# A change to a kernel

A Trainium2 kernel in Tile. Each change is traced through the code before it is run; then its result is given, and at the end why.

## The inputs

From the reference program:

~~~python
D_MODEL = 1024
BATCH = 1
SEQ = 256
DEPTH = 2
N_MIXERS = 2
N_HEADS = 8
HEAD_DIM = D_MODEL // N_HEADS
DIFF_HALF = HEAD_DIM // 2
MOBA_BLOCK = 256
MOBA_TOPK = 3
Q_BLOCK = 128
D_FF = -(-8 * D_MODEL // (3 * 256)) * 256
N_BUCKETS = 32
MAX_EXACT = N_BUCKETS // 2
MAX_DISTANCE = 2048
N_MOBA_LAYERS = (DEPTH + 1) // 2
N_DIFF_LAYERS = DEPTH // 2
RMS_EPS = 1e-6
NEG_INF = -1e30
DEPTH_2 = 1
N_MIXERS_2 = 3
CONF_CONV_WIDTH = 31
POOL_WINDOWS = (2, 4, 8, 16)
POOL_GROUPS = len(POOL_WINDOWS)
POOL_GROUP_DIM = D_MODEL // POOL_GROUPS
SHORT_CONV_WIDTH = 3
FFN_CONV_WIDTH = 3
D_FF_2 = 2816
LN_EPS = 1e-5
N_A = (DEPTH_2 + N_MIXERS_2 - 1) // N_MIXERS_2
N_B = (DEPTH_2 + N_MIXERS_2 - 2) // N_MIXERS_2
N_C = (DEPTH_2 + N_MIXERS_2 - 3) // N_MIXERS_2
_drawn_inputs = setup_inputs
def setup_inputs(seed=0):
    out = dict(first_inputs(seed))
    for name, value in second_inputs(seed + 1).items():
        if name != "x":
            out[name + "_2"] = value
    return out
def setup_inputs(seed=0):
    import zlib
    import numpy as np
    out = dict(_drawn_inputs(seed))
    spreads = {}
    factors = {'mod_b_2': 2.814,
     'norm_pre_mix_2': 5.671,
     'norm_post_mix_2': 6.04,
     'norm_pre_ffn_2': 4.676,
     'norm_post_ffn_2': 6.213,
     'a_pw1_b_2': 8.0,
     'a_dw_b_2': 7.641,
     'a_ln_g_2': 5.156,
     'a_ln_b_2': 8.0,
     'a_pw2_b_2': 8.0,
     'f_dw_b_2': 8.0}
    for name, (base, spread) in spreads.items():
        noise = np.random.default_rng([zlib.crc32(name.encode()), seed]).standard_normal(out[name].shape)
        drawn = base * np.exp(spread * noise) if base else spread * noise
        out[name] = __import__('jax').numpy.asarray(drawn.astype(out[name].dtype))
    for name, factor in factors.items():
        out[name] = (out[name] * factor).astype(out[name].dtype)
    return out
~~~

## The kernel

This version passes the check below. Parts that the changes do not touch are left out, as marked.

~~~python
import math
from contextlib import ExitStack, nullcontext
import numpy as np
import concourse.bass as bass
import concourse.tile as tile
from concourse import mybir
from concourse.masks import make_identity
from concourse._compat import with_exitstack
F32 = mybir.dt.float32
F32R = mybir.dt.float32r
AF = mybir.ActivationFunctionType
ALU = mybir.AluOpType
PSUM = bass.MemoryType.PSUM
DRAM = bass.MemoryType.DRAM
P = 128
S = 256
D = 1024
NH = 8
DH = 128
FF = 2816
NK = D // P
EPS = 1e-6
LN_EPS = 1e-5
CW = 31
N_BUCKETS = 32
MAX_DISTANCE = 2048
BIG = 1e30
DVE_TILES = 2
PE_TILES = tuple(range(DVE_TILES, D // P))
UW = S + CW
TURN = (10, 11)
def bucket_rows():
    exact = N_BUCKETS // 2
    rel = np.maximum(255 - np.arange(384), 0)
    nf = np.maximum(rel, 1).astype(np.float32)
    large = exact + (np.log(nf / np.float32(exact)) / np.float32(math.log(MAX_DISTANCE / exact))
                     * np.float32(N_BUCKETS - exact)).astype(np.int32)
    large = np.minimum(large, N_BUCKETS - 1)
    b = np.where(rel < exact, rel, large)
    return (b[None, :] == np.arange(N_BUCKETS)[:, None]).astype(np.float32)
@with_exitstack
def net(ctx: ExitStack, tc: tile.TileContext, a, out):
    nc = tc.nc
    def pool(name, bufs, **kw):
        return ctx.enter_context(tc.tile_pool(name=name, bufs=bufs, **kw))
    one = pool("one", 1)
    rawp = pool("rawp", 4)
    hlp = pool("hlp", 8)
    coef = pool("coef", 3)
    two = pool("two", 2)
    work = pool("work", 10)
    small = pool("small", 4)
    big = pool("big", 1)
    acc = pool("acc", 4, space=PSUM)
    up = pool("up", 2, space=PSUM)
    tr = pool("tr", 2, space=PSUM)
    dram = pool("dram", 1, space=DRAM)
    newest = {}
    spare = ["v", "oh", "ol"]
    def load(parts):
        if spare:
            raw = big.tile([P, 2048], F32, name="raw0", tag=spare.pop())
        else:
            raw = rawp.tile([P, 2048], F32, name="raw")
        for dst, src in parts(raw):
            nc.sync.dma_start(dst, src)
        return raw
    def parked(*tags):
        rooms = []
        for tag in tags:
            if tag == "q":
                for _ in range(2):
                    t = two.tile([P, 1024], F32R, name="park", tag=tag)
                    rooms.append(t)
            else:
                t = big.tile([P, 2, 1024], F32R, name="park", tag=tag)
                rooms += [t[:, 0, :], t[:, 1, :]]
        return rooms
    def split(raw, blocks=False, rooms=None, after=None):
        pieces = []
        for j in range(2):
            r = raw[:, 1024 * j:1024 * j + 1024]
            if rooms:
                h, l = rooms[2 * j], rooms[2 * j + 1]
            else:
                h = hlp.tile([P, 1024], F32R, name="h")
                l = hlp.tile([P, 1024], F32R, name="l")
            if blocks:
                r = raw.rearrange("p (k n) -> p k n", k=8)[:, :, j * P:j * P + P]
                h, l = (t.rearrange("p (k n) -> p k n", k=8) for t in (h, l))
            with tc.issue_after(after) if after else nullcontext():
                newest["high"] = nc.scalar.activation(h, r, AF.Copy).ins
            for k in (slice(0, 4), slice(4, 8)) if blocks else (slice(0, 512), slice(512, 1024)):
                newest["split"] = nc.vector.tensor_sub(l[:, k], r[:, k], h[:, k].bitcast(F32)).ins
            pieces.append((h, l))
        return pieces
    def rows_load(w, k0, c0):
        return load(lambda raw: [(raw.rearrange("p (k n) -> p k n", k=2),
                                  w[k0 * P:k0 * P + 256, c0:c0 + 1024].rearrange("(k p) n -> p k n", p=P))])
    def rows_unit(w, k0, c0, rooms=None):
        return split(rows_load(w, k0, c0), rooms=rooms)
    def cols_unit(w, c):
        return split(load(lambda raw: [(raw.rearrange("p (k n) -> p k n", k=8),
                                        w[:, c:c + 256].rearrange("(k p) n -> p k n", p=P))]), blocks=True)
    def half_parts(w, q, cols):
        def parts(raw):
            v = raw.rearrange("p (k n) -> p k n", k=4)
            return [(v[:, :, i * 256:i * 256 + 256],
                     w[512 * q:512 * q + 512, c:c + 256].rearrange("(k p) n -> p k n", p=P))
                    for i, c in enumerate(cols)]
        return parts
    def half_split(raw, rooms=None):
        return [tuple(t.rearrange("p (k n) -> p k n", k=2) for t in hl) for hl in split(raw, rooms=rooms)]
    def half_unit(w, q, cols, rooms=None):
        return half_split(load(half_parts(w, q, cols)), rooms=rooms)
    later = []
    def mm3(ps, lh, ll, rh, rl, start, stop):
        nc.tensor.matmul(ps, lh, rh, start=start, stop=False, skip_group_check=True)
        nc.tensor.matmul(ps, lh, rl, start=False, stop=False, skip_group_check=True)
        last = nc.tensor.matmul(ps, ll, rh, start=False, stop=stop, skip_group_check=True).ins
        for job in later:
            job[0] -= 1
        while later and later[0][0] <= 0:
            with tc.issue_after(last):
                later.pop(0)[1]()
    def flush():
        while later:
            later.pop(0)[1]()
    ident = one.tile([P, P], F32, name="ident")
    make_identity(nc, ident)
    ones32 = one.tile([P, 32], F32, name="ones32")
    nc.vector.memset(ones32, 1.0)
    mhalf = one.tile([P, 2], F32, name="mhalf")
    nc.gpsimd.memset(mhalf, -0.5)
    x = one.tile([P, 2, D], F32, name="x")
    def silu_vec(src, name, queue):
        c = one.tile([P, 8], F32, name=name + "_v")
        queue.dma_start(c, src.rearrange("(p k) -> p k", p=P))
        cs = one.tile([P, 8], F32, name=name + "_s")
        return cs, lambda: nc.scalar.activation(cs, c, AF.Silu)
# ... lines 141 to 143 left out
    def halves(t):
        return [t[:, 0:512], t[:, 512:1024]]
    def bcast(vec):
        return bass.AP(tensor=vec.tensor, offset=vec.offset, ap=[[0, P], [1, D]])
    def bcast_coef(vec):
        t = coef.tile([P, D], F32, name="coef")
        nc.sync.dma_start(t, bcast(vec))
        return t
    scratch = dram.tile([18, D], F32, name="scratch")
    bquad = one.tile([P, 256], F32, name="bquad")
    gquad = one.tile([P, 256], F32, name="gquad")
    for t in (bquad, gquad):
        nc.gpsimd.memset(t, 0.0)
    def load_quad(vec, t, queue=nc.sync):
        queue.dma_start(t.rearrange("(g r) n -> g r n", r=32)[:, 0, :], vec.rearrange("(g n) -> g n", g=4))
        return t
    def mod_load(w, j, r):
        src = w[:, j * D:j * D + D].rearrange("(p k) n -> p k n", k=8)[:, 2 * r:2 * r + 2, :]
        return load(lambda raw: [(raw.rearrange("p (k n) -> p k n", k=2), src)])
    def mod_sum(w, j, c):
        t = None
        for r in range(4):
            raw = mod_load(w, j, r)
            for kk in range(2):
                k = 2 * r + kk
                src = raw[:, 1024 * kk:1024 * kk + 1024]
                if k == 0:
                    t = one.tile([P, D], F32, name="gemv")
# ... lines 172 to 176 left out
            yield t if r == 3 else None
    def mod_finish(row, j, g, slot):
        if g is not None:
            gq = load_quad(g, gquad)
            if j % 3 == 1:
                nc.vector.scalar_tensor_tensor(row, row, 1.0, gq, op0=ALU.add, op1=ALU.mult)
            else:
                nc.vector.tensor_mul(row, row, gq)
        nc.sync.dma_start(scratch[slot].rearrange("(g n) -> g n", g=4),
                          row.rearrange("(g r) n -> g r n", r=32)[:, 0, :])
    def mod_vector(w, b, j, g, slot, c):
        bq = load_quad(b[j * D:j * D + D], bquad)
        for t in mod_sum(w, j, c):
            if t is None:
                yield
        ps = tr.tile([P, 512], F32, name="tr")
        for q in range(4):
            nc.tensor.matmul(ps[32 * q:32 * q + 32, 0:256], ones32, t[:, 256 * q:256 * q + 256],
                             start=True, stop=True, tile_position=(0, 32 * q), skip_group_check=True)
        row = work.tile([P, 256], F32, name="row", tag="w")
        nc.vector.tensor_add(row, ps[:, 0:256], bq)
        mod_finish(row, j, g, slot)
        done.add(slot)
        yield
    jobs = []
    for layer in range(3):
# ... lines 203 to 209 left out
        for j in (1, 0, 2, 4, 3, 5):
            jobs.append((w, b, j, g_of[j], layer * 6 + j, c))
    done = set()
    def background():
        for job in jobs[2:]:
            w, b, j, g, slot, c = job
            yield from mod_vector(w, b, j, g, slot, c)
    bg = background()
    plan = {"left": 0, "slots": 0, "skip": 0}
    def bg_plan(steps, slots, skip=0):
        plan.update(left=steps, slots=slots, skip=skip)
    def bg_step():
        if plan["skip"]:
            plan["skip"] -= 1
            return
        if plan["slots"] <= 0:
            return
        n = -(-plan["left"] // plan["slots"])
        plan["slots"] -= 1
        plan["left"] -= n
        for _ in range(n):
            next(bg, None)
    def fetch(layer, j):
        slot = layer * 6 + j
        while slot not in done:
            next(bg)
        return bcast_coef(scratch[slot])
    def first_columns():
        rows = work.tile([24, P], F32, name="rowsm", tag="w")
        w, b, c = jobs[0][0], jobs[0][1], jobs[0][5]
        for i, v in enumerate((b[D:2 * D], b[0:D], jobs[0][3])):
            nc.scalar.dma_start(rows[8 * i:8 * i + 8, :], v.rearrange("(k p) -> k p", p=P))
        ps = tr.tile([P, 512], F32, name="tr")
        nc.tensor.transpose(ps[:, 0:24], rows, ident[:24, :24])
        col = one.tile([P, 3, 8], F32, name="mcol")
        nc.vector.tensor_copy(col.rearrange("p i k -> p (i k)"), ps[:, 0:24])
        nc.vector.tensor_scalar(col[:, 0, :], col[:, 0, :], 1.0, None, op0=ALU.add)
        return col
    def first_rows():
        for h in range(2):
            nc.sync.dma_start(x[:, h, :], a["x"][0, h * P:h * P + P, :])
        for h in range(2):
            ss = small.tile([P, 2], F32, name="ss")
# ... lines 253 to 256 left out
            for n in range(2):
                t = two.tile([P, 512], F32, name="hn")
                nc.vector.tensor_scalar(t, src[n], r, None, op0=ALU.mult)
                ps = tr.tile([P, 512], F32, name="tr")
# ... lines 261 to 265 left out
    def first_load(t):
        w = jobs[0][0]
        tiles = []
        for i in range(4):
            m = rawp.tile([P, 2, 2, 512], F32, name="raw")
            for n, j in enumerate((1, 0)):
                nc.sync.dma_start(m[:, :, n], w[:, j * D + 512 * t:j * D + 512 * t + 512].rearrange(
                    "(p r) n -> p r n", r=8)[:, 2 * i:2 * i + 2, :])
            tiles.append(m)
        return tiles
    def first_tiles(T, t, rows, col):
        c = jobs[0][5]
        g = one.tile([P, 2, 2, 256], F32, name="fgem", tag="gemv")
        if t == 0:
            ps = tr.tile([P, 512], F32, name="tr")
# ... lines 281 to 287 left out
            ps = tr.tile([P, 512], F32, name="tr")
# ... lines 289 to 291 left out
        else:
# ... lines 293 to 298 left out
            ps = tr.tile([P, 512], F32, name="tr")
# ... lines 300 to 304 left out
        m = small.tile([P, 2, 4], F32, name="fcols")
# ... lines 306 to 309 left out
        for b in range(4):
            k = k0 + b
            v = work.tile([P, S], F32, name="fv", tag="w")
# ... lines 313 to 315 left out
    def first_project(w):
        T = new_T("t")
        col = first_columns()
        turned = first_rows()
        vals = [[acc.tile([P, 512], F32, name="acc") for _ in range(2)] for _ in range(2)]
        qk = [up.tile([P, 512], F32, name="up") for _ in range(2)]
        vw, qw = {}, {}
        def load_v(u):
            vw[u] = rows_unit(w, 2 * u, 2 * D)
        def load_qk(u):
            qw[u] = half_unit(w, u, (0, D))
        def values(k):
            wh, wl = vw[k // 2][k % 2]
            for h in range(2):
                for n in range(2):
                    sl = slice(512 * n, 512 * n + 512)
                    mm3(vals[h][n], *tok(T, k, h), wh[:, sl], wl[:, sl], k == 0, k == NK - 1)
        def heads(k):
            wh, wl = (t[:, k % 2, :] for t in qw[k // 4][k // 2 % 2])
            for i in range(2):
                for b in range(2):
                    sl = slice(256 * i + 128 * b, 256 * i + 128 * b + 128)
                    mm3(qk[i][:, 256 * b:256 * b + 256], wh[:, sl], wl[:, sl], T[0][:, k, :], T[1][:, k, :],
                        k == 0 and b == 0, k == NK - 1)
        rows = first_load(0)
        raw = [rows_load(w, 0, 2 * D), rows_load(w, 2, 2 * D)]
# ... lines 342 to 361 left out
    nb = big.tile([P, NH, S], F32, name="nb")
    def bias_tiles():
        st = hlp.tile([P, 1024], F32, name="stage", tag="h")
# ... lines 365 to 368 left out
        ps = tr.tile([P, 512], F32, name="tr")
# ... lines 370 to 372 left out
        d = dram.tile([NH, 384], F32, name="biasrows")
        nc.gpsimd.dma_start(d, u)
        tps = []
        for i in range(2):
            tp = hlp.tile([P, 1024], F32, name="toep", tag="l")
# ... lines 378 to 382 left out
        for i, tp in enumerate(tps):
            for j in range(2):
                ps = tr.tile([P, 512], F32, name="tr")
# ... lines 386 to 390 left out
    nlam = one.tile([P, 1], F32, name="nlam")
    def lam_col():
        v = a["diff_lambda"][0]
        t = work.tile([P, 4, 64], F32, name="lamv", tag="w")
        nc.gpsimd.dma_start(t, bass.AP(tensor=v.tensor, offset=v.offset, ap=[[0, P], [64, 4], [1, 64]]))
        e = small.tile([P, 2], F32, name="lame")
        j = work.tile([P, 64], F32, name="lamj", tag="w")
        for i in range(2):
            nc.vector.scalar_tensor_tensor(j, t[:, 2 * i, :], 1.0, t[:, 2 * i + 1, :], op0=ALU.mult, op1=ALU.mult,
                                           accum_out=e[:, i:i + 1])
        ex = small.tile([P, 2], F32, name="lamx")
        nc.scalar.activation(ex, e, AF.Exp)
        df = small.tile([P, 1], F32, name="lamd")
        nc.vector.tensor_sub(df, ex[:, 1:2], ex[:, 0:1])
        nc.vector.tensor_scalar(nlam, df, -lam_init, None, op0=ALU.add)
    vcol = one.tile([P, 41], F32, name="vcol")
    fcol = one.tile([P, 4, 44], F32, name="fcol")
    dcol = one.tile([P, DVE_TILES, CW], F32, name="dcol")
    def columns():
        r1 = two.tile([41, P], F32, name="rowsa", tag="kk")
        at = 0
# ... lines 412 to 415 left out
        ps = tr.tile([P, 512], F32, name="tr")
        nc.tensor.transpose(ps[:, :41], r1, ident[:41, :41])
        nc.vector.tensor_copy(vcol, ps[:, :41])
        nc.vector.tensor_scalar(vcol[:, 40:41], vcol[:, 40:41], 1.0 - lam_init, None, op0=ALU.mult)
        for i in range(4):
            rf = two.tile([44, P], F32, name="rowsf", tag="kk")
            v = a["f_dw_b_2"][0] if i == 3 else a["f_dw_w_2"][0, i]
            nc.sync.dma_start(rf, v.rearrange("(k p) -> k p", p=P))
            ps = tr.tile([P, 512], F32, name="tr")
            nc.tensor.transpose(ps[:, :44], rf, ident[:44, :44])
            nc.vector.tensor_copy(fcol[:, i, :], ps[:, :44])
        rd = two.tile([CW, DVE_TILES * P], F32, name="rowsd", tag="kk")
        nc.sync.dma_start(rd, a["a_dw_w_2"][0, :, 0:DVE_TILES * P])
        ps = tr.tile([P, 512], F32, name="tr")
        for t in range(DVE_TILES):
            nc.tensor.transpose(ps[:, t * CW:t * CW + CW], rd[:, t * P:t * P + P], ident[:CW, :CW])
        nc.vector.tensor_copy(dcol.rearrange("p t k -> p (t k)"), ps[:, :DVE_TILES * CW])
    sel = one.tile([P, 32], F32, name="sel")
    taps = one.tile([P, 8, 32], F32, name="taps")
    conv_lhs = {}
    def conv_taps():
        w = a["a_dw_w_2"][0]
        for j in range(4):
            rows = slice(32 * j, 32 * j + 32)
            nc.vector.tensor_copy(sel[rows, :], ident[rows, rows])
        for i in range(2):
            r = work.tile([P, 4, 32], F32, name="tapr", tag="w")
            if i == 1:
                nc.vector.memset(r[96:128, 3, :], 0.0)
            for q in range(4):
                m = 4 * i + q
                n = min(4, CW - 4 * m)
                nc.sync.dma_start(r[32 * q:32 * q + 32, 0:n, :],
                                  bass.AP(tensor=w.tensor, offset=w.offset + 4 * m * D, ap=[[32, 32], [D, n], [1, 32]]))
            ps = tr.tile([P, 512], F32, name="tr")
            nc.tensor.transpose(ps[:, 0:P], r.rearrange("p j c -> p (j c)"), ident)
            nc.vector.tensor_copy(taps[:, 4 * i:4 * i + 4, :].rearrange("p m t -> p (m t)"), ps[:, 0:P])
    def conv_weights(ts):
        for t in ts:
            i = PE_TILES.index(t)
            if i < 4:
                if i % 2 == 0:
                    base = big.tile([P, 2, 8, 4, 32], F32, name="dwl", tag=("oh", "ol")[i // 2])
                d = base[:, i % 2]
            elif i == 4:
                d = one.tile([P, 8, 4, 32], F32, name="dwl4", tag="gemv")
            else:
                d = coef.tile([P, 8, 4, 32], F32, name="dwl5", tag="coef")
            for m in range(8):
                nc.vector.tensor_tensor(d[:, m], taps[:, m, 4 * t:4 * t + 4].unsqueeze(2).to_broadcast([P, 4, 32]),
                                        sel[:, None, :].to_broadcast([P, 4, 32]), op=ALU.mult)
            conv_lhs[t] = d
    b_pw1, b_dw, ln_g, ln_b, subg = (vcol[:, i:j] for i, j in ((0, 16), (16, 24), (24, 32), (32, 40), (40, 41)))
    def squares(ss, i, src):
        junk = one.tile([P, 512], mybir.dt.bfloat16, name="junk")
        nc.scalar.activation(junk, src, AF.Square, scale=1.0 / 32, accum_out=ss[:, i:i + 1])
    def rstd_of(ss):
        v = small.tile([P, 1], F32, name="var")
        nc.gpsimd.tensor_scalar(v, ss[:, 0:1], ss[:, 1:2], EPS, op0=ALU.add, op1=ALU.add)
        r = small.tile([P, 1], F32, name="rstd")
        nc.gpsimd.tensor_tensor(r, v, mhalf[:, 0:1], op=ALU.pow)
        return r
    def scaled(src, by, tag="hn"):
        ss = small.tile([P, 2], F32, name="ss")
        ts = []
        for n in range(2):
            squares(ss, n, src[n])
            t = two.tile([P, 512], F32, name="hn", tag=tag)
            nc.vector.tensor_mul(t, src[n], by[n])
            ts.append(t)
        return ts, rstd_of(ss)
    def residual(h, ys, gate):
        flush()
        ts, r = scaled(ys, halves(gate))
        for n in range(2):
            sl = slice(512 * n, 512 * n + 512)
            nc.vector.scalar_tensor_tensor(x[:, h, sl], ts[n], r, x[:, h, sl], op0=ALU.mult, op1=ALU.add)
    def new_T(name):
        th = big.tile([P, NK, S], F32R, name=name + "h")
        tl = big.tile([P, NK, S], F32R, name=name + "l")
        return th, tl
    def norm_T(h, scale, shift, T):
        ts, r = scaled(halves(x[:, h, :]), scale)
        for n, t in enumerate(ts):
            nc.vector.scalar_tensor_tensor(t, t, r, shift[n], op0=ALU.mult, op1=ALU.add)
        def turn(n, t):
            ps = tr.tile([P, 512], F32, name="tr")
            for q in range(4):
                nc.tensor.transpose(ps[:, q * P:q * P + P], t[:, q * P:q * P + P], ident)
            v = ps.rearrange("p (k n) -> p k n", k=4)
            dst = [u[:, 4 * n:4 * n + 4, h * P:h * P + P] for u in T]
            nc.scalar.activation(dst[0], v, AF.Copy)
            nc.vector.tensor_sub(dst[1], v, dst[0].bitcast(F32))
        for n, t in enumerate(ts):
            later.append([TURN[h] + n, lambda n=n, t=t: turn(n, t)])
    def tok(T, k, h):
        return [t[:, k, h * P:h * P + P] for t in T]
    def rows_matmul(ps, T, unit, k0, h, nk, ns=(0, 1)):
        last = k0 + 2 == nk
        order = [(i, n) for n in ns for i in range(2)] if last else [(i, n) for i in range(2) for n in ns]
        for i, n in order:
            lh, ll = tok(T, k0 + i, h)
            wh, wl = unit[i]
            sl = slice(512 * n, 512 * n + 512)
            mm3(ps[n], lh, ll, wh[:, sl], wl[:, sl], k0 + i == 0, k0 + i == nk - 1)
    def project(T, w, c0, tags=(), between=None, early=0):
        ps = [[acc.tile([P, 512], F32, name="acc") for _ in range(2)] for _ in range(2)]
        units = []
        for u in range(4):
            units.append(rows_unit(w, 2 * u, c0, parked(*tags) if u == 0 else None))
            bg_step()
            if u == 3:
                for e in range(early):
                    rows_matmul(ps[1], T, units[e], 2 * e, 1, NK)
                    between(3 + e)
            rows_matmul(ps[0], T, units[u], 2 * u, 0, NK)
            if between and u < 3:
                between(u)
        yield 0, ps[0]
        for n in range(2):
            for u in range(early, 4):
                rows_matmul(ps[1], T, units[u], 2 * u, 1, NK, (n,))
        yield 1, ps[1]
    def cols_matmul(ps, T, unit, between=None):
        for b, (wh, wl) in enumerate(unit):
            for k in range(NK):
                mm3(ps[:, b, :], wh[:, k, :], wl[:, k, :], T[0][:, k, :], T[1][:, k, :], k == 0, k == NK - 1)
            if between:
                between()
    def lead(T, w, cols, count):
        units, tiles = [], []
        def half(j, h):
            ps = up.tile([P, 512], F32, name="up")
            for i, (wh, wl) in enumerate(units[j]):
                for kk in range(2):
                    k = 2 * i + kk
                    lh, ll = tok(T, k, h)
                    mm3(ps, lh, ll, wh[:, kk, :], wl[:, kk, :], k == 0, k == NK - 1)
            nc.scalar.activation(tiles[j][:, h, :], ps, AF.Copy)
        for j in range(count):
            units.append([pc for q in range(2) for pc in half_unit(
                w, q, [c + 256 * j for c in cols], parked("v", "nb") if j == q == 0 else None)])
            t = two.tile([P, 2, 512], F32, name="led", tag="q")
            tiles.append(t)
            half(j, 0)
        for j in range(count):
            half(j, 1)
            for b in range(2):
                ps = tr.tile([P, 512], F32, name="tr")
                for i in range(2):
                    for h in range(2):
                        c0 = 256 * i + 128 * b
                        nc.tensor.transpose(ps[:, 256 * i + 128 * h:256 * i + 128 * h + 128],
                                            tiles[j][:, h, c0:c0 + 128], ident)
                yield ps.rearrange("p (b n) -> p b n", b=2)
    def col_blocks(T, w, cols, n, count=2):
        yield from lead(T, w, cols, count)
        for j in range(count, n // 2):
            units = [cols_unit(w, c + 256 * j) for c in cols]
            for b in range(2):
                ps = up.tile([P, 512], F32, name="up")
                pv = ps.rearrange("p (b n) -> p b n", b=2)
                cols_matmul(pv, T, [u[b] for u in units])
                yield pv
    def block(diff, i, blk, q, kk, v, T):
        n = blk + 1
        nk = P * n
        qs = slice(blk * P, blk * P + P)
        nc2 = 2 if diff else 1
        ps = [up.tile([P, 512], F32, name="up") for _ in range(nc2)]
        mn = small.tile([P, nc2, 2], F32, name="mn")
        sm = small.tile([P, nc2, 2], F32, name="sm")
        for b in range(2):
            for c in range(nc2):
                rows = slice(64 * c, 64 * c + 64) if diff else slice(0, P)
                nc.tensor.matmul(ps[c][:, 256 * b:256 * b + nk], q[rows, b, qs], kk[rows, b, 0:nk], start=True,
                                 stop=True, skip_group_check=True)
        e = {}
        for b in range(2):
            for c in range(nc2):
                s = e[b, c] = work.tile([P, nk], F32, name="sc", tag="w")
# ... lines 597 to 600 left out
        r = small.tile([P, nc2, 2], F32, name="rs")
        nc.vector.reciprocal(r, sm)
        if diff:
            rl = small.tile([P, 2], F32, name="rl")
            nc.vector.scalar_tensor_tensor(rl, r[:, 1, :], nlam, sm[:, 0, :], op0=ALU.mult, op1=ALU.mult)
        for b in range(2):
            if diff:
                nc.vector.scalar_tensor_tensor(e[b, 0], e[b, 1], rl[:, b:b + 1], e[b, 0], op0=ALU.mult, op1=ALU.add)
            else:
                nc.vector.tensor_scalar(e[b, 0], e[b, 0], r[:, 0, b:b + 1], None, op0=ALU.mult)
        if i < 3:
            yield
        yield
        pt = tr.tile([P, 512], F32, name="tr")
        for b in range(2):
            for k in range(n):
                nc.tensor.transpose(pt[:, (n * b + k) * P:(n * b + k) * P + P], e[b, 0][:, k * P:k * P + P], ident)
        et = two.tile([P, 2, n, P], F32, name="et", tag="hn")
        nc.scalar.activation(et.rearrange("p b k n -> p (b k n)"), pt[:, 0:2 * nk], AF.Copy)
        yield
        roomy = 2 * i + blk < 5
        po = acc.tile([P, 512], F32, name="acc") if roomy else tr.tile([P, 512], F32, name="tr")
        for b in range(2):
            vs = slice((2 * i + b) * DH, (2 * i + b) * DH + DH)
            for k in range(n):
                lr = (v[:, k, vs], et[:, b, k, :])
                nc.tensor.matmul(po[:, b * P:b * P + P], *(lr[::-1] if diff else lr), start=k == 0, stop=k == blk,
                                 skip_group_check=True)
        pv, pn = (po[:, j:j + 256].rearrange("p (b n) -> p b n", b=2) for j in (0, 256))
        dst = [t[:, 2 * i:2 * i + 2, qs] for t in T]
        if not diff:
            nc.scalar.activation(dst[0], pv, AF.Copy)
            nc.vector.tensor_sub(dst[1], pv, dst[0].bitcast(F32))
            return
        ss = small.tile([P, 2], F32, name="oss")
        junk = one.tile([P, 512], mybir.dt.bfloat16, name="junk")
        for b in range(2):
            nc.scalar.activation(junk[:, 0:128], pv[:, b, :], AF.Square, scale=r[:, 0, b:b + 1],
                                 accum_out=ss[:, b:b + 1])
        var = small.tile([P, 2], F32, name="ovar")
        nc.gpsimd.tensor_scalar(var, ss, 1.0 / DH, EPS, op0=ALU.mult, op1=ALU.add)
        rn = small.tile([P, 2], F32, name="orstd")
        nc.gpsimd.tensor_tensor(rn, var, mhalf, op=ALU.pow)
        o = work.tile([P, 2, P], F32, name="on", tag="w")
        for b in range(2):
            nc.vector.tensor_scalar(o[:, b, :], pv[:, b, :], r[:, 0, b:b + 1], rn[:, b:b + 1], op0=ALU.mult,
                                    op1=ALU.mult)
        if roomy:
            yield
        yield
        for b in range(2):
            nc.tensor.transpose(pn[:, b, :], o[:, b, :], ident)
        nc.scalar.activation(dst[0], pn, AF.Identity, scale=subg)
        nc.vector.scalar_tensor_tensor(dst[1], pn, subg, dst[0].bitcast(F32), op0=ALU.mult, op1=ALU.subtract)
    def attention(diff, T, w_qkv, w_o, first):
        v = big.tile([P, 2, D], F32, name="v")
        pairs = []
        scale = -float(DH // (2 if diff else 1)) ** -0.5
        def pair(pq, pk):
            q = two.tile([P, 2, S], F32, name="q")
            nc.scalar.activation(q, pq.rearrange("p (b n) -> p b n", b=2), AF.Copy, scale=scale)
            yield
            kk = two.tile([P, 2, S], F32, name="kk")
            nc.scalar.activation(kk, pk.rearrange("p (b n) -> p b n", b=2), AF.Copy)
            pairs.append((q, kk))
        if first:
            T, qk, vals = first_project(w_qkv)
            for h, ps in enumerate(vals):
                for n in range(2):
                    nc.scalar.activation(v[:, h, 512 * n:512 * n + 512], ps[n], AF.Copy)
            for _ in pair(*qk):
                pass
            next(bias)
            lam_col()
        else:
            for h, ps in project(T, w_qkv, 2 * D, ("oh", "ol")):
                for n in range(2):
                    nc.scalar.activation(v[:, h, 512 * n:512 * n + 512], ps[n], AF.Copy)
        O = new_T("o")
        flight, waiting = [], []
        def step(new):
            if new and waiting:
                flight.append(waiting.pop(0))
            for g in flight[::-1]:
                if next(g, flight) is flight:
                    flight.remove(g)
        turns = [0]
        def slot():
            turns[0] += 1
            step(turns[0] % 2)
        def heads(i):
            q, kk = pairs[i]
            for blk in range(2):
                waiting.append(block(diff, i, blk, q, kk, v, O))
        if first:
            heads(0)
        for i in range(len(pairs), 4):
            pq = acc.tile([P, 512], F32, name="acc")
            cols_matmul(pq.rearrange("p (b n) -> p b n", b=2), T, cols_unit(w_qkv, 256 * i), slot)
            bg_step()
            pk = acc.tile([P, 512], F32, name="acc")
# ... lines 702 to 708 left out
        def between(u):
            step(True)
            while u == 3 and (waiting or flight):
                step(True)
        yield from project(O, w_o, 0, (), between, 1)
    def swiglu(T, w_in, w_out, hooks):
        NCH = FF // 256
        LAG = 2
        ups, ms, hid, downs = {}, {}, {}, {}
        banks = [[acc.tile([P, 512], F32, name="acc") for _ in range(2)] for _ in range(2)]
        def up_load(j):
            ups[j] = [pc for q in range(2) for pc in half_unit(w_in, q, [256 * j, FF + 256 * j],
                                                               parked("v", "q") if j == q == 0 else None)]
        def up_half(j, h):
            ps = up.tile([P, 512], F32, name="up")
            for i, (wh, wl) in enumerate(ups[j]):
                for kk in range(2):
                    k = 2 * i + kk
                    lh, ll = tok(T, k, h)
                    mm3(ps, lh, ll, wh[:, kk, :], wl[:, kk, :], k == 0, k == NK - 1)
            ms[j, h] = gated(ps)
        def gated(ps):
            g = work.tile([P, 256], F32, name="sg", tag="w")
            nc.scalar.activation(g, ps[:, 0:256], AF.Silu)
            m = work.tile([P, 256], F32, name="m", tag="w")
            nc.vector.tensor_mul(m, g, ps[:, 256:512])
            return m
        def parts(v, shape, room=None):
            mh, ml = room or [work.tile(shape, F32R, name=n, tag="w") for n in ("mh", "ml")]
            nc.scalar.activation(mh, v, AF.Copy)
            nc.vector.tensor_sub(ml, v, mh.bitcast(F32))
            return mh, ml
        def turn(j, h):
            m = ms.pop((j, h))
            ps = tr.tile([P, 512], F32, name="tr")
            for i in range(2):
                nc.tensor.transpose(ps[:, i * P:i * P + P], m[:, i * P:i * P + P], ident)
            m = parts(ps[:, 0:256].rearrange("p (b n) -> p b n", b=2), [P, 2, P])
            for b in range(2):
                hid[2 * j + b, h] = [t[:, b, :] for t in m]
        def up_cols(j):
            units = [cols_unit(w_in, c + 256 * j) for c in (0, FF)]
            kept = two.tile([P, 2, 2, S], F32R, name="kept", tag="q") if j >= NCH - 2 else None
            for b in range(2):
                ps = up.tile([P, 512], F32, name="up")
                cols_matmul(ps.rearrange("p (b n) -> p b n", b=2), T, [u[b] for u in units])
                m = parts(gated(ps), [P, S], kept and [kept[:, b, i] for i in range(2)])
                for h in range(2):
                    hid[2 * j + b, h] = [t[:, h * P:h * P + P] for t in m]
        def down_half(j, h, ns=(0, 1)):
            for n in ns:
                sl = slice(512 * n, 512 * n + 512)
                for b, (wh, wl) in enumerate(downs[j]):
                    mm3(banks[h][n], *hid[2 * j + b, h], wh[:, sl], wl[:, sl],
                        j == 0 and b == 0, j == NCH - 1 and b == 1)
        for j in range(LAG):
            up_load(j)
# ... lines 766 to 790 left out
    def conformer(T, w1, w2, b2):
        lw = conv_lhs
        ud = dram.tile([D, UW], F32, name="ud")
        us = {}
        z = None
        for t, pv in enumerate(col_blocks(T, w1, [0, D], NK)):
            if t == 0:
                z = big.tile([P, NK, S], F32, name="z", tag="nb")
            if t == 4:
                conv_weights(PE_TILES[4:])
            sg = work.tile([P, S], F32, name="sg", tag="w")
            nc.scalar.activation(sg, pv[:, 1, :], AF.Sigmoid, bias=b_pw1[:, 8 + t:9 + t])
            if t in PE_TILES:
                u = two.tile([P, UW], F32, name="up", tag="kk")
            else:
                if not us:
                    ub = big.tile([P, DVE_TILES, UW], F32, name="ud", tag="v")
# ... lines 808 to 814 left out
        def conv_dve(ts):
            for t in ts:
                nc.scalar.activation(z[:, t, :], us[t][:, 0:S], AF.Identity, scale=dcol[:, t, 0:1],
                                     bias=b_dw[:, t:t + 1])
            for i in range(1, CW):
                for t in ts:
                    nc.vector.scalar_tensor_tensor(z[:, t, :], us[t][:, i:i + S], dcol[:, t, i:i + 1], z[:, t, :],
                                                   op0=ALU.mult, op1=ALU.add)
        ends = {}
        def conv_pe(t, h):
            ur = hlp.tile([P, 4, P + 28], F32, name="ur", tag="hl"[t % 2])
# ... lines 826 to 829 left out
            ps = acc.tile([P, 512], F32, name="acc")
# ... lines 831 to 836 left out
        G = new_T("t")
        def ln_stats(h):
            hs = slice(h * P, h * P + P)
            pss = []
            st = small.tile([P, 2, 6], F32, name="bst")
            for n in range(2):
                ps = tr.tile([P, 512], F32, name="tr")
# ... lines 844 to 848 left out
            mv = small.tile([P, 2], F32, name="bmv")
            nc.vector.bn_aggr(mv, st)
            var = small.tile([P, 1], F32, name="var")
            nc.gpsimd.tensor_scalar(var, mv[:, 1:2], LN_EPS, None, op0=ALU.add)
            r = small.tile([P, 1], F32, name="rstd")
            nc.gpsimd.tensor_tensor(r, var, mhalf[:, 0:1], op=ALU.pow)
            ts = []
            for n in range(2):
                t = two.tile([P, 512], F32, name="hn")
                nc.vector.tensor_scalar(t, pss[n], mv[:, 0:1], r, op0=ALU.subtract, op1=ALU.mult)
                ts.append(t)
            return ts
        def ln_apply(h, ts):
            hs = slice(h * P, h * P + P)
            for n, t in enumerate(ts):
                ps = up.tile([P, 512], F32, name="up")
                sv = two.tile([P, 4, P], F32, name="sv", tag="kk")
                for q in range(4):
                    nc.tensor.transpose(ps[:, q * P:q * P + P], t[:, q * P:q * P + P], ident)
                for q in range(4):
                    k = 4 * n + q
                    nc.scalar.activation(sv[:, q, :], ps[:, q * P:q * P + P], AF.Silu, scale=ln_g[:, k:k + 1],
                                         bias=ln_b[:, k:k + 1])
                dst = [g[:, 4 * n:4 * n + 4, hs] for g in G]
                nc.scalar.activation(dst[0], sv, AF.Copy)
                nc.vector.tensor_sub(dst[1], sv, dst[0].bitcast(F32))
        conv_dve(range(DVE_TILES))
        for t in PE_TILES:
# ... lines 877 to 884 left out
        def between(u):
            if u == 0:
                ts.extend(ln_stats(1))
            elif u == 2:
                ln_apply(1, ts)
        bb = two.tile([P, D], F32, name="bb", tag="q")
        nc.sync.dma_start(bb, bcast(b2))
        for h, ps in project(G, w2, 0, (), between):
            ys = []
            for n in range(2):
                y = two.tile([P, 512], F32, name="y", tag="kk")
# ... lines 896 to 898 left out
    def conv_ffn(T, w_up, w_down):
        NT = FF // P
        banks = [[acc.tile([P, 512], F32, name="acc") for _ in range(2)] for _ in range(2)]
        hid, downs = {}, {}
        blocks = col_blocks(T, w_up, [0, FF], NT)
        def up_tile(t):
            pv = next(blocks)
            zz = two.tile([P, 2, S], F32, name="zz", tag="q")
            for b in range(2):
                f = b * 22 + t
                nc.scalar.activation(zz[:, b, :], pv[:, b, :], AF.Identity, scale=fcol[:, 2, f:f + 1],
                                     bias=fcol[:, 3, f:f + 1])
                for i in range(2):
                    lag = 2 - i
                    nc.vector.scalar_tensor_tensor(zz[:, b, lag:], pv[:, b, 0:S - lag], fcol[:, i, f:f + 1],
                                                   zz[:, b, lag:], op0=ALU.mult, op1=ALU.add)
            g = work.tile([P, 256], F32, name="sg", tag="w")
            nc.scalar.activation(g, zz[:, 0, :], AF.Silu)
            m = work.tile([P, 256], F32, name="m", tag="w")
            nc.vector.tensor_mul(m, g, zz[:, 1, :])
            mh = work.tile([P, S], F32R, name="mh", tag="w")
            ml = work.tile([P, S], F32R, name="ml", tag="w")
            nc.scalar.activation(mh, m, AF.Copy)
            nc.vector.tensor_sub(ml, m, mh.bitcast(F32))
            hid[t] = (mh, ml)
        def down_half(t, h, ns=(0, 1)):
            mh, ml = (m[:, h * P:h * P + P] for m in hid[t])
            wh, wl = downs[t // 2][t % 2]
            for n in ns:
                sl = slice(512 * n, 512 * n + 512)
                mm3(banks[h][n], mh, ml, wh[:, sl], wl[:, sl], t == 0, t == NT - 1)
        late = []
        LAG = 2
        for t in range(NT + LAG):
            if t < NT:
                up_tile(t)
                bg_step()
            d = t - LAG
            if d >= 0:
                if d % 2 == 0:
                    downs[d // 2] = rows_unit(w_down, d, 0)
                down_half(d, 0)
                if d < NT - 4:
                    down_half(d, 1)
                else:
                    late.append(d)
        yield 0, banks[0]
        for n in range(2):
            for d in late:
                down_half(d, 1, (n,))
        yield 1, banks[1]
    T = None
    bias = bias_tiles()
    hooks = ({4: columns, 6: conv_taps}, {5: lambda: conv_weights(PE_TILES[0:2]), 7: lambda: conv_weights(PE_TILES[2:4])})
    stages = []
    for layer in range(2):
        w_qkv, w_o = ((a["moba_w_qkv"][0], a["moba_w_o"][0]), (a["diff_w_qkv"][0], a["diff_w_o"][0]))[layer]
        stages.append((layer, 2, lambda T, l=layer, q=w_qkv, o=w_o: attention(l == 1, T, q, o, l == 0)))
        stages.append((layer, 5, lambda T, l=layer: swiglu(T, a["ffn_w_in"][l], a["ffn_w_out"][l], hooks[l])))
    stages.append((2, 2, lambda T: conformer(T, a["a_pw1_w_2"][0], a["a_pw2_w_2"][0], a["a_pw2_b_2"][0])))
    stages.append((2, 5, lambda T: conv_ffn(T, a["f_up_w_2"][0], a["f_down_w_2"][0])))
    plans = ((12, 6, 0), (16, 17), (12, 12), (20, 17), (0, 0), (4, 4, 4))
    for i, (layer, gate, run) in enumerate(stages):
        bg_plan(*plans[i])
        for h, ys in run(T):
            if h == 0:
                g = fetch(layer, gate)
                if i + 1 < len(stages):
                    l2, j2 = (layer, 3) if gate == 2 else (layer + 1, 0)
                    scale, shift = halves(fetch(l2, j2 + 1)), halves(fetch(l2, j2))
                    T = new_T("o" if i == 4 else "t")
# ... lines 970 to 976 left out
_INS = ["x", "c", "rel_bias", "ada_w", "ada_b", "norm_g", "moba_w_qkv", "moba_w_o", "diff_w_qkv", "diff_w_o",
# ... lines 978 to 980 left out
def kernel(**inputs):
    import concourse.bacc as _bacc
    from concourse.bass_utils import run_bass_kernel_spmd as _run
    nc = _bacc.Bacc("TRN2", target_bir_lowering=False, num_devices=1)
    arrays, aps = {}, {}
    host = {n: np.ascontiguousarray(inputs[n]) for n in _INS}
    host["hot"] = bucket_rows()
    host["flip"] = np.ascontiguousarray(np.eye(P, dtype=np.float32)[::-1])
    for n, v in host.items():
        arrays[f"in_{n}_dram"] = v
        aps[n] = nc.dram_tensor(f"in_{n}_dram", v.shape, mybir.dt.from_np(v.dtype), kind="ExternalInput").ap()
    out = nc.dram_tensor("out_0_dram", (1, S, D), F32, kind="ExternalOutput").ap()
# ... lines 993 to 997 left out
~~~

## The check

Each version is built for the chip and then run in the instruction-level simulator with its race detector on. The run must end, and the outputs must be finite and agree with the reference within bounds. A version can fail by a data race, a semaphore race, a deadlock, NaN or inf, wrong values, a read of memory that it has not written, or a refusal by the build. The simulator fills memory that was never written with NaN and refuses most reads of bytes that still belong to an earlier tile. Tile gives a tile its slot at its first write; tiles of one tag take their slots in the order in which the code first writes them, while other ready work may be reordered; a deadlock over slots is found when the kernel is built.

## Change 1, to the kernel above

~~~diff
--- before.py
+++ after.py
@@ -56,10 +56,12 @@
     tr = pool("tr", 2, space=PSUM)
     dram = pool("dram", 1, space=DRAM)
     newest = {}
-    spare = ["v", "oh", "ol"]
+    raw0 = big.tile([P, 2048], F32, name="raw0", tag="v")
+    raws = big.tile([P, 2, 2048], F32, name="raws", tag="o")
+    spare = [raw0, raws[:, 0, :], raws[:, 1, :]]
     def load(parts):
         if spare:
-            raw = big.tile([P, 2048], F32, name="raw0", tag=spare.pop())
+            raw = spare.pop()
         else:
             raw = rawp.tile([P, 2048], F32, name="raw")
         for dst, src in parts(raw):
@@ -73,8 +75,9 @@
                     t = two.tile([P, 1024], F32R, name="park", tag=tag)
                     rooms.append(t)
             else:
-                t = big.tile([P, 2, 1024], F32R, name="park", tag=tag)
-                rooms += [t[:, 0, :], t[:, 1, :]]
+                n = 4 if tag == "o" else 2
+                t = big.tile([P, n, 1024], F32R, name="park", tag=tag)
+                rooms += [t[:, i, :] for i in range(n)]
         return rooms
     def split(raw, blocks=False, rooms=None, after=None):
         pieces = []
@@ -114,15 +117,17 @@
     def half_unit(w, q, cols, rooms=None):
         return half_split(load(half_parts(w, q, cols)), rooms=rooms)
     later = []
-    def mm3(ps, lh, ll, rh, rl, start, stop):
-        nc.tensor.matmul(ps, lh, rh, start=start, stop=False, skip_group_check=True)
-        nc.tensor.matmul(ps, lh, rl, start=False, stop=False, skip_group_check=True)
-        last = nc.tensor.matmul(ps, ll, rh, start=False, stop=stop, skip_group_check=True).ins
+    def passed(last):
         for job in later:
             job[0] -= 1
         while later and later[0][0] <= 0:
             with tc.issue_after(last):
                 later.pop(0)[1]()
+    def mm3(ps, lh, ll, rh, rl, start, stop):
+        nc.tensor.matmul(ps, lh, rh, start=start, stop=False, skip_group_check=True)
+        nc.tensor.matmul(ps, lh, rl, start=False, stop=False, skip_group_check=True)
+        last = nc.tensor.matmul(ps, ll, rh, start=False, stop=stop, skip_group_check=True).ins
+        passed(last)
     def flush():
         while later:
             later.pop(0)[1]()
@@ -216,14 +221,21 @@
             yield from mod_vector(w, b, j, g, slot, c)
     bg = background()
     plan = {"left": 0, "slots": 0, "skip": 0}
+    wanted, early = [], {}
     def bg_plan(steps, slots, skip=0):
         plan.update(left=steps, slots=slots, skip=skip)
+    def read_early():
+        for slot in wanted:
+            if slot in done and slot not in early:
+                early[slot] = bcast_coef(scratch[slot])
     def bg_step():
         if plan["skip"]:
             plan["skip"] -= 1
             return
         if plan["slots"] <= 0:
+            read_early()
             return
+        read_early()
         n = -(-plan["left"] // plan["slots"])
         plan["slots"] -= 1
         plan["left"] -= n
@@ -233,7 +245,7 @@
         slot = layer * 6 + j
         while slot not in done:
             next(bg)
-        return bcast_coef(scratch[slot])
+        return early.pop(slot) if slot in early else bcast_coef(scratch[slot])
     def first_columns():
         rows = work.tile([24, P], F32, name="rowsm", tag="w")
         w, b, c = jobs[0][0], jobs[0][1], jobs[0][5]
@@ -432,7 +444,7 @@
         nc.vector.tensor_copy(dcol.rearrange("p t k -> p (t k)"), ps[:, :DVE_TILES * CW])
     sel = one.tile([P, 32], F32, name="sel")
     taps = one.tile([P, 8, 32], F32, name="taps")
-    conv_lhs = {}
+    conv_lhs, conv_base = {}, []
     def conv_taps():
         w = a["a_dw_w_2"][0]
         for j in range(4):
@@ -454,9 +466,9 @@
         for t in ts:
             i = PE_TILES.index(t)
             if i < 4:
-                if i % 2 == 0:
-                    base = big.tile([P, 2, 8, 4, 32], F32, name="dwl", tag=("oh", "ol")[i // 2])
-                d = base[:, i % 2]
+                if i == 0:
+                    conv_base.append(big.tile([P, 4, 8, 4, 32], F32, name="dwl", tag="o"))
+                d = conv_base[0][:, i]
             elif i == 4:
                 d = one.tile([P, 8, 4, 32], F32, name="dwl4", tag="gemv")
             else:
@@ -491,9 +503,8 @@
             sl = slice(512 * n, 512 * n + 512)
             nc.vector.scalar_tensor_tensor(x[:, h, sl], ts[n], r, x[:, h, sl], op0=ALU.mult, op1=ALU.add)
     def new_T(name):
-        th = big.tile([P, NK, S], F32R, name=name + "h")
-        tl = big.tile([P, NK, S], F32R, name=name + "l")
-        return th, tl
+        t = big.tile([P, NK, 2, S], F32R, name=name)
+        return t[:, :, 0, :], t[:, :, 1, :], t
     def norm_T(h, scale, shift, T):
         ts, r = scaled(halves(x[:, h, :]), scale)
         for n, t in enumerate(ts):
@@ -503,13 +514,13 @@
             for q in range(4):
                 nc.tensor.transpose(ps[:, q * P:q * P + P], t[:, q * P:q * P + P], ident)
             v = ps.rearrange("p (k n) -> p k n", k=4)
-            dst = [u[:, 4 * n:4 * n + 4, h * P:h * P + P] for u in T]
+            dst = [u[:, 4 * n:4 * n + 4, h * P:h * P + P] for u in T[:2]]
             nc.scalar.activation(dst[0], v, AF.Copy)
             nc.vector.tensor_sub(dst[1], v, dst[0].bitcast(F32))
         for n, t in enumerate(ts):
             later.append([TURN[h] + n, lambda n=n, t=t: turn(n, t)])
     def tok(T, k, h):
-        return [t[:, k, h * P:h * P + P] for t in T]
+        return [t[:, k, h * P:h * P + P] for t in T[:2]]
     def rows_matmul(ps, T, unit, k0, h, nk, ns=(0, 1)):
         last = k0 + 2 == nk
         order = [(i, n) for n in ns for i in range(2)] if last else [(i, n) for i in range(2) for n in ns]
@@ -542,6 +553,18 @@
                 mm3(ps[:, b, :], wh[:, k, :], wl[:, k, :], T[0][:, k, :], T[1][:, k, :], k == 0, k == NK - 1)
             if between:
                 between()
+    def cols_sum(T, blocks):
+        s = two.tile([P, 2, S], F32, name="s", tag="hn")
+        for b, (wh, wl) in enumerate(blocks):
+            ps = (up, tr)[b].tile([P, 512], F32, name=("up", "tr")[b])
+            for k in range(NK):
+                nc.tensor.matmul(ps, wh[:, k, :], T[2][:, k].rearrange("p i n -> p (i n)"), start=k == 0, stop=False,
+                                 skip_group_check=True)
+                passed(nc.tensor.matmul(ps[:, 0:S], wl[:, k, :], T[0][:, k, :], start=False, stop=k == NK - 1,
+                                        skip_group_check=True).ins)
+            nc.scalar.activation(s[:, b, :], ps[:, S:2 * S], AF.Copy)
+            nc.vector.tensor_add(s[:, b, :], ps[:, 0:S], s[:, b, :])
+        return s
     def lead(T, w, cols, count):
         units, tiles = [], []
         def half(j, h):
@@ -573,10 +596,7 @@
         for j in range(count, n // 2):
             units = [cols_unit(w, c + 256 * j) for c in cols]
             for b in range(2):
-                ps = up.tile([P, 512], F32, name="up")
-                pv = ps.rearrange("p (b n) -> p b n", b=2)
-                cols_matmul(pv, T, [u[b] for u in units])
-                yield pv
+                yield cols_sum(T, [u[b] for u in units])
     def block(diff, i, blk, q, kk, v, T):
         n = blk + 1
         nk = P * n
@@ -627,7 +647,7 @@
                 nc.tensor.matmul(po[:, b * P:b * P + P], *(lr[::-1] if diff else lr), start=k == 0, stop=k == blk,
                                  skip_group_check=True)
         pv, pn = (po[:, j:j + 256].rearrange("p (b n) -> p b n", b=2) for j in (0, 256))
-        dst = [t[:, 2 * i:2 * i + 2, qs] for t in T]
+        dst = [t[:, 2 * i:2 * i + 2, qs] for t in T[:2]]
         if not diff:
             nc.scalar.activation(dst[0], pv, AF.Copy)
             nc.vector.tensor_sub(dst[1], pv, dst[0].bitcast(F32))
@@ -673,7 +693,7 @@
             next(bias)
             lam_col()
         else:
-            for h, ps in project(T, w_qkv, 2 * D, ("oh", "ol")):
+            for h, ps in project(T, w_qkv, 2 * D, ("o",)):
                 for n in range(2):
                     nc.scalar.activation(v[:, h, 512 * n:512 * n + 512], ps[n], AF.Copy)
         O = new_T("o")
@@ -750,9 +770,8 @@
             units = [cols_unit(w_in, c + 256 * j) for c in (0, FF)]
             kept = two.tile([P, 2, 2, S], F32R, name="kept", tag="q") if j >= NCH - 2 else None
             for b in range(2):
-                ps = up.tile([P, 512], F32, name="up")
-                cols_matmul(ps.rearrange("p (b n) -> p b n", b=2), T, [u[b] for u in units])
-                m = parts(gated(ps), [P, S], kept and [kept[:, b, i] for i in range(2)])
+                s = cols_sum(T, [u[b] for u in units])
+                m = parts(gated(s.rearrange("p b n -> p (b n)")), [P, S], kept and [kept[:, b, i] for i in range(2)])
                 for h in range(2):
                     hid[2 * j + b, h] = [t[:, h * P:h * P + P] for t in m]
         def down_half(j, h, ns=(0, 1)):
@@ -869,7 +888,7 @@
                     k = 4 * n + q
                     nc.scalar.activation(sv[:, q, :], ps[:, q * P:q * P + P], AF.Silu, scale=ln_g[:, k:k + 1],
                                          bias=ln_b[:, k:k + 1])
-                dst = [g[:, 4 * n:4 * n + 4, hs] for g in G]
+                dst = [g[:, 4 * n:4 * n + 4, hs] for g in G[:2]]
                 nc.scalar.activation(dst[0], sv, AF.Copy)
                 nc.vector.tensor_sub(dst[1], sv, dst[0].bitcast(F32))
         conv_dve(range(DVE_TILES))
@@ -957,9 +976,10 @@
         stages.append((layer, 5, lambda T, l=layer: swiglu(T, a["ffn_w_in"][l], a["ffn_w_out"][l], hooks[l])))
     stages.append((2, 2, lambda T: conformer(T, a["a_pw1_w_2"][0], a["a_pw2_w_2"][0], a["a_pw2_b_2"][0])))
     stages.append((2, 5, lambda T: conv_ffn(T, a["f_up_w_2"][0], a["f_down_w_2"][0])))
-    plans = ((12, 6, 0), (16, 17), (12, 12), (20, 17), (0, 0), (4, 4, 4))
+    plans = ((12, 8), (16, 17), (12, 12), (20, 17), (0, 0), (4, 4, 4))
     for i, (layer, gate, run) in enumerate(stages):
         bg_plan(*plans[i])
+        wanted[:] = (2, 4, 3) if i == 0 else ()
         for h, ys in run(T):
             if h == 0:
                 g = fetch(layer, gate)
~~~

### Trace

1. The hunks, in order.
 - `spare`: holds three views (`raw0` on tag "v", two halves of `raws` on tag "o") instead of tag names.
 - `parked`: gives four rooms for "o".
 - `mm3`: its job counting moves to `passed`.
 - `wanted`, `early`, `read_early`: new; `bg_step` and `fetch` use them; pool `coef`.
 - `conv_weights`: one "o" tile of four parts replaces the "oh"/"ol" tiles.
 - `new_T`: one tile [P, 8, 2, 256]; returns two strided views and the tile. Loops over T become `T[:2]`.
 - `cols_sum`: new; banks from `up` and `tr`, result in SBUF on tag "hn". Used by `col_blocks` and `up_cols`.
 - attention parks in "o"; the stage-0 plan is (12, 8); `wanted` is set per stage.

2. Tags and bytes. The old "oh" and "ol" held 8 x 256 x 4 = 8192 bytes each. The new "o" holds 8 x 2 x 256 x 4 = 16384; `raws` is 2 x 2048 x 4 = 16384, park is 4 x 1024 x 4, and dwl is 4 x 8 x 4 x 32 x 4, all 16384. Tag "t" likewise merges "th" and "tl". `s` is 2 x 256 x 4 = 2048, equal to an "hn" tile of 512 floats. The total does not grow.

3. Does the shared slot "o" close a cycle? The order of first writes is: `raws` (first weight loads), layer-0 O, park in layer-1 attention, layer-1 O, dwl in the second swiglu, then `new_T("o")` at `i == 4`. `raws` is read only by the splits of the first loads, traced before any `block` writes O. Park is read by `rows_matmul` for units[0]; `project(T, w_qkv, ...)` is exhausted before `O = new_T("o")`. Layer-1 O is last read in the w_o project, before swiglu hook 5 writes dwl. The conv_pe reads come before the conformer's final project yields, and the new "o" T is made after that yield. Every earlier tenant has finished in program order, so the chain runs forward.

4. Does `spare` hand out the right memory? The pops give `raws[:, 1, :]`, `raws[:, 0, :]`, then `raw0`. Each is a [P, 2048] view, so `raw[:, 1024 * j:...]` and `raw.rearrange("p (k n) -> p k n", ...)` work. `raw0` precedes `v` on its tag: first_project needs `rows_load` for four units, and `v` is filled after it. `raws` is made once at the top but takes its slot at the first DMA.

5. Parked rooms: `split` wants rooms 0..3. `("o",)` gives four of [P, 1024]; `("v", "nb")` and `("v", "q")` still give 2 + 2. The counts agree.

6. T as a triple. `T[0] = t[:, :, 0, :]` and `T[1] = t[:, :, 1, :]` are [P, 8, 256], partition dim first. `tok`, `turn`, `block` and `ln_apply` slice with `[:2]`; otherwise a third entry would be indexed wrongly. The printed `heads` and `cols_matmul` index 0 and 1 only. The T writes in first_tiles are left out, so they stay undecided. `T[2][:, k]` is [P, 2, 256] with steps 256 and 1, so it flattens to 512 contiguous floats: th_k, then tl_k.

7. `cols_sum` arithmetic. At k = 0 the wide matmul starts with output [P, 512], 2048 bytes, exactly one bank. It overwrites all columns and sets their bits; the narrow one adds wl x th into columns 0:256. k = 3 adds to both halves. At k = 7 the narrow one carries stop. Result: columns 0:256 = wh·th + wl·th, columns 256:512 = wh·tl. The sum is the three products of `mm3`. Does the upper half, never given a stop, matter? The Trainium skill's PSUM page says `last_mm` has no observable effect, and the calls carry `skip_group_check=True`. The moving operand of 512 is at the maximum, and both operands are F32R.

8. Evacuation. ACT copies `ps[:, S:2 * S]` into `s[:, b, :]`; DVE then adds `ps[:, 0:S]` and `s[:, b, :]`. That is one PSUM input, the other in SBUF, output in SBUF, all from partition 0. DVE waits for ACT through `s`, so the two reads of one bank cannot meet; the skill's collision rule forbids such overlap. The in-place add uses equal offsets. Both halves of `s` are written before any consumer.

9. Consumers. `up_cols` passes `p (b n)`: gate in 0:256, value in 256:512, as `gated` reads `ps[:, 0:256]` and `ps[:, 256:512]`. `col_blocks` yields [P, 2, S], the shape `pv[:, b, :]` expects; SBUF is a legal source for ACT and DVE. Conformer lines 808 to 814 are left out.

10. Can "hn" starve, with two slots? `norm_T` holds two "hn" tiles per half until `turn`, after at most 12 passes. Before the first `cols_sum` of a stage, `lead` or the two `up_load` chunks run at least 16 passes on half 0 and more on half 1, each calling `passed`. The queue is therefore empty by then. `residual` calls `flush()` first, and at that time the last `s` has been consumed. ln_stats begins after `col_blocks` ends. The "hn" order holds.

11. Can "tr" or "up" starve? One block holds one `up` and one `tr`, out of two each. Transposes from `turn` or hooks, if interleaved, take the other `tr` and are evacuated independently. A lead bank is consumed before the generator resumes. `passed` is called once per k per b, 16 in all, as `cols_matmul` did.

12. Early coefficients. Jobs[2:] for layer 0 begin with 2, 4, 3; each takes four steps, so 12 steps finish them. `done.add(slot)` follows the DMA into `scratch[slot]`, and `read_early` checks `done`, so the read is traced after its write. Steps run 2, 2, 2, 2, 1, 1, 1, 1. At most three coef tiles are made, for three slots; `fetch` pops 2, then 4 and 3, or loads the missing ones. Could a popped slot be read again? `bg_step` in project runs before `yield 0`, and `wanted` is emptied at stage 1, so no reload occurs. `project`'s parameter `early` shadows only inside `project`.

13. conv_weights. The call for `PE_TILES[0:2]` appends the base at i == 0; the later call uses indices 2 and 3 of that tile. `d[:, m]` is [P, 4, 32] as before.

14. Weighing. No fault was met. The riskiest access is the interleaved wide matmul with its PSUM halves; `start=k == 0` over all 512 columns and the ordered copy-then-add close it. The "hn" slot for `s` comes next, closed by the pass counts. The remaining doubt lies in unseen lines. The forecast is a pass.

Verdict before the run: it passes the check (chance of passing: 82 in 100).

### Result

The version passed the check. It also gave the right result on a Trainium2 chip.

## Why change 1 passed

A near version deadlocked:

~~~text
DeadlockException: Deadlock detected!
Tile dwl4_7405 (needed by I-7406, InstTensorTensor from kernel.py::465) is waiting for a slot of tag 'gemv' of pool 'one' (bufs=1); all of that tag's slots are held by gemv_6922.
Tile coef_8358 (needed by I-8359, InstDMACopy from kernel.py::150) is waiting for a slot of tag 'coef' (without tag= or offset=, a tile's tag is its name) of pool 'coef' (bufs=3); all of that tag's slots are held by coef_8354, coef_8356, dwl5_7414.
[cut]
~~~

From that version to this one (the hunks that bear on the fault; 18 others are left out):

~~~diff
--- before.py
+++ after.py
@@ -958,7 +977,8 @@
     stages.append((2, 2, lambda T: conformer(T, a["a_pw1_w_2"][0], a["a_pw2_w_2"][0], a["a_pw2_b_2"][0])))
     stages.append((2, 5, lambda T: conv_ffn(T, a["f_up_w_2"][0], a["f_down_w_2"][0])))
-    plans = ((13, 8, 0), (16, 17), (12, 12), (20, 17), (0, 0), (4, 4, 4))
+    plans = ((12, 8), (16, 17), (12, 12), (20, 17), (0, 0), (4, 4, 4))
     for i, (layer, gate, run) in enumerate(stages):
         bg_plan(*plans[i])
+        wanted[:] = (2, 4, 3) if i == 0 else ()
         for h, ys in run(T):
             if h == 0:
~~~

The easiest place to break is a background sum left half done when `conv_weights(PE_TILES[4:])` takes the one "gemv" slot for `dwl4`. Each background job takes four steps: three `yield`s after partial sums, then one after `done.add(slot)`. Between its first and last step it holds the tile `name="gemv"`.

Here `plans` gives 12, 16, 12 and 20 steps before the conformer, whose own plan is `(0, 0)`. That is 60 steps, exactly 15 of the 16 jobs in `jobs[2:]`, so no sum is open when `dwl4` is written. The last job runs as a whole under `(4, 4, 4)` in `conv_ffn`.

The near version had `(13, 8, 0)`: 61 steps. One step of the last job was already traced, and its other three come only in `conv_ffn`. Its message says that `dwl4_7405` waits for 'gemv', held by `gemv_6922`, which is that open sum. The coef wait, with `dwl5_7414` among the holders, is likely a consequence: `conv_pe` is partly left out.

The rule comes from the code (one buffer in pool "one", shared by tag) and the message. `(12, 8)` restores the multiple of four that `(12, 6, 0)` also had. `read_early` adds no step, because it reads only slots in `done`.

The trace in hindsight. The forecast was right. Steps 7 and 8 carry the arithmetic and the ordered evacuation of `cols_sum`, and step 12 counts correctly: four steps a job, 12 for slots 2, 4 and 3.

The decisive place was only half reached. Step 12 did not carry the count on to 60 before the conformer, and step 13 stopped at indices 0 to 3, leaving out `dwl4` on "gemv" and `dwl5` on "coef". Step 14 named PSUM halves as the main risk.

The T writes in step 6, the consumers in step 9 and the `conv_pe` order in step 3 rested partly on left-out lines. The passing run settles that the build finds no slot cycle and the values agree; the chip run gave the right result as well.

To carry over. When a change edits a schedule of background steps, add the steps up to each point where another tile takes the same single-buffer tag, and check that no multi-step sum is open there.
